# A change to a kernel

A Trainium2 kernel in Tile. Each change is traced through the code before it is run; then its result is given, and at the end why.

## The inputs

From the reference program:

~~~python
D_MODEL = 1024
BATCH = 1
SEQ = 512
DEPTH = 2
MLA_HEADS = 8
MLA_NOPE_DIM = 128
MLA_ROPE_DIM = 64
MLA_V_DIM = 128
MLA_Q_RANK = 384
MLA_KV_RANK = 256
ROPE_THETA = 10000.0
SWA_Q_HEADS = 16
SWA_KV_HEADS = 4
SWA_HEAD_DIM = 64
WINDOW = 128
REL_BUCKETS = 32
REL_MAX_DIST = 128
D_FF = 4 * D_MODEL
BLOCK = 128
LN_EPS = 1e-5
RMS_EPS = 1e-6
kernel_name = 'yoco_mla_swa_sink_t5_deepnorm'
_drawn_inputs = setup_inputs
def setup_inputs(seed: int = 0) -> dict:
    key = jax.random.key(seed)
    ks = jax.random.split(key, 20)
    n_a = DEPTH // 2
    n_b = DEPTH - n_a
    beta = (8 * DEPTH) ** -0.25
    f32 = jnp.float32
    def nrm(k, shape, fan_in, gain=1.0):
        return jax.random.normal(k, shape, f32) * (gain * fan_in ** -0.5)
    in_w = MLA_Q_RANK + MLA_KV_RANK + MLA_ROPE_DIM
    kv_k = nrm(ks[8], (D_MODEL, 1, SWA_KV_HEADS * SWA_HEAD_DIM), D_MODEL)
    kv_v = nrm(ks[9], (D_MODEL, 1, SWA_KV_HEADS * SWA_HEAD_DIM), D_MODEL, beta)
    return {
        'x': jax.random.normal(ks[0], (BATCH, SEQ, D_MODEL), f32),
        'mla_w_in': nrm(ks[1], (n_a, D_MODEL, in_w), D_MODEL),
        'mla_g_q': 1.0 + 0.05 * jax.random.normal(ks[2], (n_a, MLA_Q_RANK), f32),
        'mla_g_kv': 1.0 + 0.05 * jax.random.normal(ks[3], (n_a, MLA_KV_RANK), f32),
        'mla_w_uq': nrm(ks[4], (n_a, MLA_Q_RANK, MLA_HEADS, MLA_NOPE_DIM + MLA_ROPE_DIM), MLA_Q_RANK),
        'mla_w_uk': nrm(ks[5], (n_a, MLA_KV_RANK, MLA_HEADS, MLA_NOPE_DIM), MLA_KV_RANK),
        'mla_w_uv': nrm(ks[6], (n_a, MLA_KV_RANK, MLA_HEADS, MLA_V_DIM), MLA_KV_RANK, beta),
        'mla_w_o': nrm(ks[7], (n_a, MLA_HEADS * MLA_V_DIM, D_MODEL), MLA_HEADS * MLA_V_DIM, beta),
        'kv_w_shared': jnp.concatenate([kv_k, kv_v], axis=1).reshape(D_MODEL, 2 * SWA_KV_HEADS * SWA_HEAD_DIM),
        'swa_w_q': nrm(ks[10], (n_b, D_MODEL, SWA_Q_HEADS * SWA_HEAD_DIM), D_MODEL),
        'swa_sinks': 0.5 * jax.random.normal(ks[11], (n_b, SWA_Q_HEADS), f32),
        'swa_w_o': nrm(ks[12], (n_b, SWA_Q_HEADS * SWA_HEAD_DIM, D_MODEL), SWA_Q_HEADS * SWA_HEAD_DIM, beta),
        'rel_bias': 0.5 * jax.random.normal(ks[13], (REL_BUCKETS, SWA_Q_HEADS), f32),
        'mlp_w_up': nrm(ks[14], (DEPTH, D_MODEL, D_FF), D_MODEL),
        'mlp_w_down': nrm(ks[15], (DEPTH, D_FF, D_MODEL), D_FF, beta),
        'ln_mix_g': 1.0 + 0.05 * jax.random.normal(ks[16], (DEPTH, D_MODEL), f32),
        'ln_mix_b': 0.02 * jax.random.normal(ks[17], (DEPTH, D_MODEL), f32),
        'ln_mlp_g': 1.0 + 0.05 * jax.random.normal(ks[18], (DEPTH, D_MODEL), f32),
        'ln_mlp_b': 0.02 * jax.random.normal(ks[19], (DEPTH, D_MODEL), f32),
    }
def setup_inputs(seed=0):
    import zlib
    import numpy as np
    out = dict(_drawn_inputs(seed))
    spreads = {}
    factors = {'mla_g_q': 8.0, 'mla_g_kv': 8.0, 'mla_w_uk': 2.722, 'swa_sinks': 22.926, 'rel_bias': 4.223}
    for name, (base, spread) in spreads.items():
        noise = np.random.default_rng([zlib.crc32(name.encode()), seed]).standard_normal(out[name].shape)
        drawn = base * np.exp(spread * noise) if base else spread * noise
        out[name] = __import__('jax').numpy.asarray(drawn.astype(out[name].dtype))
    for name, factor in factors.items():
        out[name] = (out[name] * factor).astype(out[name].dtype)
    return out
~~~

## The kernel

This version passes the check below. Parts that the changes do not touch are left out, as marked.

~~~python
import math
from contextlib import ExitStack
import numpy as np
import concourse.bass as bass
from concourse import mybir
F32 = mybir.dt.float32
F32R = mybir.dt.float32r
AF = mybir.ActivationFunctionType
ALU = mybir.AluOpType
PSUM = bass.MemoryType.PSUM
DRAM = bass.MemoryType.DRAM
P = 128
D = 1024
S = 512
NT = S // P
KD = D // P
QR, KVR = 384, 256
H = 8
NOPE, ROPE = 128, 64
FF = 4096
NFF = 4
SQH, SKVH, SHD = 16, 4, 64
GRP = SQH // SKVH
ALPHA = math.sqrt(2.0)
MLA_SCALE = (NOPE + ROPE) ** -0.5
SWA_SCALE = SHD ** -0.5
NEG = -3.0e38
LN_EPS, RMS_EPS = 1e-5, 1e-6
BANDW = 384
POOL_O, POOL_SO = (0, 2), (0, 1, 2, 6, 7)
WARM = 9
ON_POOL = ("w_h", "w_o", "w_sq", "w_so")
# ... lines 33 to 39 stand in the diff
    with ExitStack() as top:
        cp = top.enter_context(tc.tile_pool(name="cp", bufs=1))
        wp = top.enter_context(tc.tile_pool(name="wp", bufs=1))
        xp = top.enter_context(tc.tile_pool(name="xp", bufs=1))
        sp = top.enter_context(tc.tile_pool(name="sp", bufs=1))
        xtok = top.enter_context(tc.tile_pool(name="xtok", bufs=1))
        ps = top.enter_context(tc.tile_pool(name="ps", bufs=1, space=PSUM))
        dr = top.enter_context(tc.tile_pool(name="dr", bufs=1, space=DRAM))
        in_order = [False]
        class Ordered:
            def __init__(self, engine):
                self.engine = engine
            def __getattr__(self, name):
                f = getattr(self.engine, name)
                if not in_order[0]:
                    return f
                return lambda *args, **kw: tc.keep_in_program_order(f(*args, **kw))
        class Engines:
            vector, scalar, gpsimd = Ordered(core.vector), Ordered(core.scalar), Ordered(core.gpsimd)
            def __getattr__(self, name):
                return getattr(core, name)
        nc = Engines()
        n_names = [0]
        lo, hi = slice(0, 64), slice(64, 128)
        def nm(s):
            n_names[0] += 1
            return f"{s}_{n_names[0]}"
        def bank(cols=512, tag="mm", bufs=6):
            return ps.tile([P, cols], F32, tag=tag, bufs=bufs, name=nm(tag), padded_shape=[P, 512])
        def tbank():
            return bank(512, "tr", 2)
        def f32(ap):
            return ap.bitcast(F32)
        def split(dst_h, dst_l, src, engine=None, keep=False):
            high = nc.scalar.activation(dst_h, src, AF.Copy)
            if keep:
                pe(high)
            with behind(state.pop("open", None)):
                low = (engine or nc.vector).tensor_sub(dst_l, src, f32(dst_h))
            if pinned[0] and engine is None:
                pe(low)
            return high, low
# ... lines 82 to 85 left out
        def behind(pair):
            both = ExitStack()
            for ins in pair or ():
# ... lines 89 to 93 left out
        def group(dst, pairs, first=True, last=True, **kw):
            for i, (st, mv) in enumerate(pairs):
# ... lines 96 to 110 left out
        def queue(name, ap, low=nc.vector, after=None):
            index = len(stream)
            def make(pieces=1, between=None):
                cols = ap.shape[-1]
                raw = at_hand.pop(index) if index in at_hand else raw_tile()
                wh, wl = tiles_of_weights()
                for j in range(pieces):
# ... lines 118 to 123 left out
                    with behind((state[after],) if after else None):
                        state["plain"] = split(wh[:, c], wl[:, c], raw[:, c], low)
                return wh, wl
            def fetch(raw):
# ... lines 128 to 130 left out
            fetchers[index] = fetch
            stream.append((name, make))
            off_ring.append(False)
        def aside_of(i):
# ... lines 135 to 138 left out
            pair = mp.tile([P, 2, 1024], F32R, tag=tag, bufs=bufs, name=nm("w_" + tag))
            return pair[:, 0], pair[:, 1]
        mlp_pool = [None]
        def queue_seven(name, key, chunk):
# ... lines 143 to 155 left out
            def grown(a, jp, *more, aside=None):
                wh, wl = tiles_of_weights(aside)
                after = None
                if aside and not early:
                    after = state.pop("plain", None)
                elif (key, a, jp, bool(more)) == ("U", "b", 0, True):
                    after = state.get("s4")
                elif (key, a, more) == ("U", "a", (1, 0)):
                    after = state.pop(("s2", jp), None)
# ... lines 165 to 168 left out
                if more:
# ... lines 170 to 173 left out
                    if aside:
                        later.append(add_more)
# ... lines 176 to 193 left out
            def alone(jp, aside=None):
# ... lines 195 to 197 left out
                with behind(state["plain"] if aside else state.pop("f1", None) if key == "D" else None):
# ... lines 199 to 209 left out
            def add(n, asides=(None, None)):
                for jp, aside in enumerate(asides):
                    make = (lambda jp=jp, aside=aside: of[n](jp, aside)) if aside else (lambda jp=jp: of[n](jp))
                    stream.append((name, make))
                    off_ring.append(aside is not None)
# ... lines 215 to 230 left out
        for h in range(1, H):
            if h == 4:
                queue("w_uv", io["w_uv"][1])
            queue("w_h", io["w_h"][h], nc.gpsimd, {1: "cq", 2: "q", 3: "qr"}.get(h))
# ... lines 235 to 242 left out
        def mlp_stream(l):
            holds.append(len(stream) + 2)
# ... lines 245 to 250 left out
            preloads.append(add["U", 0].preload)
            for i, (which, q, n) in enumerate(steps_of()):
# ... lines 253 to 258 left out
            ends.append(len(stream))
# ... lines 260 to 282 left out
        def weights(name):
# ... lines 284 to 291 left out
            got, wh, wl = ready.pop(i)
# ... lines 293 to 298 left out
        class Feat:
# ... lines 300 to 305 left out
            def turn(self, t):
# ... lines 307 to 316 left out
        def load_x(k, n):
            at = k // 4, slice(k % 4, k % 4 + n)
            src, high, low = xraw[at[0]][:, at[1], :], x0.hs[at[0]][:, at[1], :], x0.ls[at[0]][:, at[1], :]
            if k > 1:
                fetch_x(k, n, nc.sync)
            if k == 0:
                pe(nc.vector.tensor_copy(high, src))
                state["open"] = (nc.vector.tensor_sub(low, src, f32(high)),)
                pe(*state["open"])
                return
            with behind(state["plain"] if k == 1 else None):
                split(high, low, src)
# ... lines 329 to 374 left out
        def load_gb(which, l):
            if which == "mix":
# ... lines 377 to 408 left out
        def layer_norm(t, gb, dst=None, last=False):
# ... lines 410 to 414 left out
            while t == 0 and later:
                with behind((state["rs"],)):
                    later.pop(0)()
# ... lines 418 to 441 left out
        class TokMajor:
# ... lines 443 to 451 left out
            def part(self, t, kp):
                while len(self.w) <= kp:
                    self.w.append(weights(self.name))
                if t not in self.b:
                    self.b[t] = bank()
                self.group(self.b[t], t, kp, self.w[kp])
                self.done.add((t, kp))
                if kp == 3:
                    self.evac(t, slice(0, 512), self.b[t])
            def finish(self, gb=None, dst=None, early=None, gb_at=None):
                for kp in range(4):
                    for t in range(NT):
                        if (t, kp) not in self.done:
                            self.part(t, kp)
                    if kp == gb_at:
                        gb = gb()
                if gb is not None:
                    ws = [weights(self.name) for _ in range(4)]
                    if callable(gb):
                        gb = gb()
                    for t in range(NT):
                        b = bank()
                        for kp in range(4):
                            self.group(b, t, kp, ws[kp])
                        pinned[0] = True
                        with tc.high_priority():
                            self.evac(t, slice(512, D), b)
                        with tc.high_priority():
                            layer_norm(t, gb, dst)
                        prepare(early[t])
                        pinned[0] = False
                        if t in (1, 2):
                            with tc.high_priority():
                                dst.turn(t - 1)
                else:
                    bs = [bank() for _ in range(NT)]
                    for kp in range(4):
                        w = weights(self.name)
                        for t in range(NT):
# ... lines 491 to 497 stand in the diff
                if u + ahead < n:
                    scores(*units[u + ahead])
                target = total * (u + ahead + 1) / (n + ahead)
                while at < len(fill) and (spent < target or fill[at][1] <= u) and fill[at][2] <= u:
                    fill[at][3]()
                    spent += fill[at][0]
                    at += 1
# ... lines 505 to 512 stand in the diff
                f[3]()
            for f in rest:
                f()
            for u in range(n, n + lag):
                if (u - lag) % per == per - 1:
                    mix(units[u - lag][0])
        stats = [None] * NT
        def count(t, c):
            n = 256 if t == NT - 1 else 512
            if stats[t] is None:
                stats[t] = sp.tile([P, D // n, 6], F32, tag="bn", bufs=4, name=nm("bn"), padded_shape=[P, 4, 6])
            for i in range(c.start // n, c.stop // n):
                pin(nc.vector.bn_stats(stats[t][:, i, :], xs[t][:, i * n : (i + 1) * n]))
                if i == 0:
                    m2 = stats[t][:, 0, 2:3]
                    pin(nc.vector.tensor_scalar(m2, m2, LN_EPS * D, None, ALU.add))
        def add_scaled(t, c, b):
            pin(nc.vector.scalar_tensor_tensor(xs[t][:, c], xs[t][:, c], ALPHA, b, ALU.mult, ALU.add))
        def add_plain(t, c, b):
            nc.vector.tensor_add(xs[t][:, c], b, xs[t][:, c])
        def add_scaled_last(t, c, b):
            add_scaled(t, c, b)
            count(t, c)
        def add_last(t, c, b):
            add_plain(t, c, b)
            count(t, c)
        def feat_major(src, w, dst, cols=slice(0, S), ks=range(KD)):
            wh, wl = w
            for k in ks:
                kc = slice(k * P, (k + 1) * P)
                group(dst, three(wh[:, kc], wl[:, kc], src.h(k, cols), src.l(k, cols)), k == 0, k == KD - 1)
        def begin(src, names, evacs, between):
            state["hold"] = first_v + 1
            ws = [weights(name) for name in names]
            def products(half_):
                late = []
                for w, evac in zip(ws, evacs):
                    cols = slice(half_ * 256, half_ * 256 + 256)
                    b = bank(256)
                    feat_major(src, w, b, cols)
                    late.append((evac, cols, b))
                return late
            late = products(0)
            for i, f in enumerate(between):
                with tc.high_priority():
                    src.turn(NT - 2 + i)
# ... lines 559 to 584 left out
        class XFactors(Factors):
# ... lines 586 to 595 left out
            def turn(self, t):
                half_, tk = t // 2, slice(t % 2 * P, (t % 2 + 1) * P)
                if t == NT - 1:
                    self.b = self.scratch()
                    with tc.issue_after(self.low[1].ins):
# ... lines 601 to 604 left out
                for n in range(2):
                    pt = tbank().rearrange("p (a b) -> p a b", a=4)
                    pts.append(pt)
# ... lines 608 to 610 left out
                    if half_ == 0:
                        high = self.part(n + 1, 0)[:, :, tk]
                        nc.scalar.activation(high, pt, AF.Copy)
                    nc.scalar.activation(f32(self.xf[half_][:, n, :, tk]), pt, AF.Copy)
                    if half_ == 0:
                        nc.vector.tensor_sub(self.part(n + 1, 1)[:, :, tk], pt, f32(high))
                if half_ == 1:
# ... lines 618 to 622 left out
                    self.low = split(self.part(5, 0)[:, :, tk], self.part(5, 1)[:, :, tk], self.a[:, :, tk], keep=True)
                if t == NT - 1:
                    for i in (1, 0):
                        tk = slice(i * P, (i + 1) * P)
                        if i == 0:
                            with tc.issue_after(self.low[1].ins):
# ... lines 629 to 631 left out
            def rest(self):
# ... lines 633 to 639 left out
        def mlp(src, gb, dst, mp, layer):
            u2 = [mp.tile([P, 512], F32, name=nm("u2")) for _ in range(2)]
# ... lines 642 to 645 left out
            class Block:
# ... lines 647 to 660 left out
                def up(self, n):
                    w = [weights("up")]
                    if (self.q, n) == (0, 5):
                        src.rest()
                    w.append(weights("up"))
                    for j in range(4):
                        self.up_part(n, j, w[j // 2])
                        if j % 2:
                            self.up_out(n, j // 2)
                            if j == 3:
                                self.up_end(n)
                        if (self.q, n) == (0, 1) and j in (0, 3):
                            with tc.high_priority():
                                src.turn(NT - 2 + j // 3)
                def up_part(self, n, j, w):
                    b = self.bank(("U", {3: 3}.get(n) or own_bank[n]), j // 2)
# ... lines 677 to 684 left out
                def up_end(self, n):
                    done = {6: "a11", 7: "a21", 4: "a22"}.get(n)
                    if done:
                        with behind(state.get("first") if self.q == 0 and n in (7, 4) else None):
                            nc.scalar.activation(self.g[done], self.g[done], AF.Relu)
                            nc.scalar.activation(self.g[done], self.g[done], AF.Square)
                def up_out(self, n, i):
                    pairs = slice(2 * i, 2 * i + 2)
                    of = lambda key: self.banks[("U", key), i].rearrange("p (a b) -> p a b", a=2)
                    first = state.get("first") if self.q == 0 and n in (7, 4) else None
# ... lines 695 to 698 left out
                    elif n == 2:
                        with behind(state.pop("s4", None) if i == 1 else None):
# ... lines 701 to 714 left out
                def factor(self, n):
                    f = mp.tile([P, 2, 4, 256], F32R, tag="fac", bufs=3, name=nm("fac"))
                    g = [self.g.get(a) for a in ("a11", "a12", "a21", "a22")]
                    pair = split(f[:, 0], f[:, 1], self.down.sum(n, *g))
                    if (self.q, n) == (0, 1):
                        state["f1"] = state["first"] = pair
                    self.fac[n] = f
                def down_(self, n):
                    w = [weights("down") for _ in range(2)]
                    f = self.fac.pop(n)
                    key = {3: 5}.get(n) or own_bank[n]
# ... lines 726 to 738 left out
                def down_out(self, n, t, b):
                    add = add_scaled if self.q == 0 else add_plain
                    if n == 1 and self.q == 0:
                        nc.vector.tensor_copy(u2[t], b)
                    elif n in (1, 6):
                        nc.vector.tensor_add(u2[t], b, u2[t])
# ... lines 745 to 754 left out
            class LastBlock(Block):
# ... lines 756 to 761 left out
                def fetch(self, n):
# ... lines 763 to 770 left out
                        for m in (1, 5, 6) if n == 1 else (n,):
                            self.raw[m] = [quad[:, 2 * jp : 2 * jp + 2] for jp in range(2)]
                    for jp in range(2):
                        pe(nc.sync.dma_start(self.raw[n][jp], of[jp]))
                def grow(self, n, r, c):
                    for jp in range(2):
                        nc.gpsimd.dma_start(self.raw[n][jp], self.chunk(r, c, jp), accum_op=ALU.add)
                def high(self, n, jp):
                    if n in (5, 3):
                        pair = tiles_of_weights()
                    else:
                        both = xp.tile([P, 2, 1024], F32R, tag="xt", bufs=8, name=nm("wx"))
                        pair = both[:, 0], both[:, 1]
                    self.w[n][jp] = pair
                    nc.scalar.activation(pair[0], self.raw[n][jp].rearrange("p a b -> p (a b)"), AF.Copy)
                def low(self, n, jp, engine):
                    wh, wl = self.w[n][jp]
                    engine.tensor_sub(wl, self.raw[n][jp].rearrange("p a b -> p (a b)"), f32(wh))
                def sum_up(self, n):
                    self.vs = getattr(self, "vs", {})
                    self.vs[n] = self.down.sum(n, *[self.g.get(a) for a in ("a11", "a12", "a21", "a22")])
                def factor_high(self, n):
                    if n in (1, 2, 4, 6):
                        self.sum_up(n)
                    self.fac[n] = f = mp.tile([P, 2, 4, 256], F32R, tag="fac", bufs=3, name=nm("fac"))
                    nc.scalar.activation(f[:, 0], self.vs[n], AF.Copy)
                def factor_low(self, n):
                    f = self.fac[n]
                    nc.vector.tensor_sub(f[:, 1], self.vs[n], f32(f[:, 0]))
                def into_bank(self, key, t, src):
                    nc.scalar.activation(self.bank(("D", key), t), src, AF.Copy)
                def copy_out(self, key, t, to):
                    nc.scalar.activation(to, self.bank(("D", key), t), AF.Copy)
                def times(self, n, t, key):
                    self.product(self.bank(("D", key), t), self.fac[n], t, self.w[n], False)
                def tops(self, t):
                    nc.vector.tensor_add(xs[t][:, lows], self.bank(("D", 2), t), u2[t])
                    count(t, lows)
# ... lines 809 to 815 stand in the diff
                    self.mv[t] = mv = sp.tile([P, 2], F32, tag="mv", bufs=4, name=nm("mv"))
                    nc.vector.bn_aggr(mv, stats[t])
                    stats[t] = None
                    self.r[t] = rsqrt_of(mv[:, 1:2])
                def centre(self, t):
                    x = xs[t]
                    nc.vector.scalar_tensor_tensor(x, x, self.mv[t][:, 0:1], self.gb[0], ALU.subtract, ALU.mult)
                def scale(self, t):
                    nc.scalar.activation(xs[t], xs[t], AF.Copy, scale=self.r[t])
                def shift(self, t):
                    nc.gpsimd.tensor_add(xs[t], xs[t], self.gb[1])
                    if dst is None:
                        pe(nc.sync.dma_start(out[t * P : (t + 1) * P, :], xs[t]))
                def low_right(self, t):
                    take(2 + t, highs, self.bank(("D", 1), t))
                    count(2 + t, highs)
                def low_left(self, t, i=0, n=1):
                    c = slice(i * 512 // n, (i + 1) * 512 // n)
                    b = self.ends[t, i]
                    self.product(b, self.fac[4], t, self.w[4], False, c)
                    nc.vector.tensor_add(xs[2 + t][:, c], b, u2[t][:, c])
                    count(2 + t, c)
                def fill_end(self, t, i=0, n=1):
                    c = slice(i * 512 // n, (i + 1) * 512 // n)
                    self.ends[t, i] = b = bank(512 // n)
                    nc.scalar.activation(b, xs[2 + t][:, c], AF.Copy)
                def run(self, gb):
                    plan = []
                    def at(time, f, *args):
                        plan.append((time, len(plan), lambda: f(*args)))
                    def up_half(n, i):
                        w = weights("up")
                        for j in (2 * i, 2 * i + 1):
                            self.up_part(n, j, w)
                    def vectors():
                        self.gb = gb()
                    pool, vector = nc.gpsimd, nc.vector
                    state["hold"] = state["next"]
                    end = dst is None
                    for i, (n, start) in enumerate(((6, -17.3), (7, -11.5), (4, -5.8))):
                        for half_ in range(2):
                            at(start + 2.9 * half_, up_half, n, half_)
                            at(start + 2.9 * half_ + 3.1, self.up_out, n, half_)
# ... lines 859 to 877 stand in the diff
                    at(-5.9, self.low, 2, 0, pool)
                    at(-5.0, self.low, 2, 1, pool)
                    at(-5.9, self.fetch, 4)
# ... lines 881 to 894 stand in the diff
                    at(3.2, self.sum_up, 5)
                    at(4.5, self.factor_high, 5)
                    at(5.4, self.times, 2, 0, 2)
                    at(5.5, self.factor_low, 5)
                    at(5.5, self.copy_out, 1, 0, u2[0])
                    at(6.2, self.copy_out, 1, 1, u2[1])
# ... lines 901 to 914 stand in the diff
                        at(11.2 + jp, self.high, 4, jp)
# ... lines 916 to 934 stand in the diff
                    at(19.7, self.copy_out, 5, 0, xs[0][:, highs])
                    at(19.8, self.factor_low, 7)
                    at(20.4, self.fill_end, 0)
                    at(20.9, self.low, 4, 0, vector)
                    at(20.9, self.low, 4, 1, vector)
                    at(21.8, self.times, 6, 0, 1)
                    at(22.0, self.copy_out, 5, 1, xs[1][:, highs])
                    for i in range(1 + end):
                        at(22.1, self.fill_end, 1, i, 1 + end)
                    at(22.6, self.factor_high, 4)
# ... lines 945 to 953 stand in the diff
                    at(30.2, self.copy_out, 1, 0, u2[0])
                    at(31.0, self.low_right, 0)
                    at(31.1, self.scale, 1)
                    at(32.1, self.shift, 1)
                    at(32.2, self.low_left, 0)
                    at(34.4, self.moments, 2)
                    at(34.5, self.centre, 2)
                    at(34.6, self.times, 7, 1, 1)
                    at(36.0, self.copy_out, 1, 1, u2[1])
                    at(36.0, self.scale, 2)
                    at(36.1, self.low_right, 1)
                    at(37.1, self.shift, 2)
                    if end:
                        parts = []
                        at(36.2, lambda: parts.extend(last_tokens(self.gb)))
                        for i in range(2):
                            at(38.0 + i, self.low_left, 1, i, 2)
                        at(40.0, lambda: last_norm(self.gb, *parts))
                    else:
# ... lines 973 to 979 stand in the diff
                        at(39.0, self.moments, 3)
                        at(39.1, self.centre, 3)
                        at(39.2, self.scale, 3)
                        at(39.3, self.shift, 3)
                        at(39.4, next_weights, 1)
                    for _, _, f in sorted(plan, key=lambda x: x[:2]):
                        f()
            blocks = [(LastBlock if q == NFF - 1 else Block)(q) for q in range(NFF)]
            last = blocks[NFF - 1]
            steps = list(steps_of())
            at = {}
            for i, (which, q, n) in enumerate(steps):
                if which == "D":
                    i_q = steps.index(("U", q, {1: 6, 2: 2}.get(n, 4)))
                    end = ("U", q + 1, {2: 2, 3: 2}.get(n, 6))
                    i_last = steps.index(end) - 1 if end in steps else len(steps) - 1
                    at.setdefault(i_q if (q, n) == (0, 1) else max(min(i - 2, i_last), i_q), []).append((q, n))
            for i, (which, q, n) in enumerate(steps):
                if which == "U":
                    blocks[q].up(n)
                else:
                    blocks[q].down_(n)
                for q_, n_ in sorted(at.get(i, ()), key=lambda x: [y[2] for y in steps if y[0] == "D" and y[1] == x[0]].index(x[1])):
                    blocks[q_].factor(n_)
            in_order[0] = True
            last.run(gb)
            in_order[0] = False
        sums = {(l, n, jp): dr.tile([P, 1040], F32, name=nm("sums")) for l in range(2) for n in (7, 4) for jp in range(2)}
        def sum_of(l, n, jp):
            return sums[l, n, jp][:, 0:1024].rearrange("p (a b) -> p a b", a=2)
        def sum_quarters(i, l, jp):
            chunk = down(l, NFF - 1)
            if i == 0:
                pe(nc.sync.dma_start(sum_of(l, 7, jp), chunk(1, 1, jp)))
            elif i == 1:
                nc.gpsimd.dma_start(sum_of(l, 7, jp), chunk(0, 1, jp), accum_op=ALU.add)
            elif i == 2:
                pe(nc.sync.dma_start(sum_of(l, 4, jp), sum_of(l, 7, jp)))
            else:
                r = (0, 1)[i - 3]
                nc.gpsimd.dma_start(sum_of(l, 4, jp), chunk(r, 0, jp), accum_op=ALU.add)
        ed = dr.tile([SQH, BANDW], F32, name="ed")
        band = dr.tile([SQH, P, 256], F32, name="band")
        with tc.tile_pool(name="mla", bufs=1) as mp:
# ... lines 1024 to 1036 left out
            cq.append(mp.tile([P, 2, S], F32R, name="cq2"))
# ... lines 1038 to 1057 left out
            def normed_t(nrm, fs, g, dst):
                for f in fs:
# ... lines 1060 to 1062 left out
                    high, low = dst[f] if isinstance(dst[f], tuple) else (dst[f][:, 0, :], dst[f][:, 1, :])
                    state["cq"] = nc.scalar.activation(high, pt, AF.Copy, scale=g[:, f : f + 1])
                    nc.vector.scalar_tensor_tensor(low, pt, g[:, f : f + 1], f32(high), ALU.mult, ALU.subtract)
# ... lines 1066 to 1109 left out
            for t in range(NT):
                with tc.high_priority():
                    kvn.append(normed(kvb[t], KVR))
# ... lines 1113 to 1122 left out
            for t in range(NT):
# ... lines 1124 to 1141 left out
                with tc.high_priority():
                    qn.append(normed(qb[t], QR))
            v_h, v_l = [], []
            def values_in():
                v_h.append(xp.tile([P, NT, S], F32R, tag="xt", bufs=8, name=nm("vh")))
                v_l.append(xp.tile([P, NT, S], F32R, tag="xt", bufs=8, name=nm("vl")))
# ... lines 1148 to 1174 left out
            def pair_rotary(hp):
# ... lines 1176 to 1179 left out
                for j, own in enumerate((lo, hi)):
                    state["qr"] = nc.scalar.activation(qr[j][own, :], pt[own, :], AF.Copy)
                for j, (own, other) in enumerate(((lo, hi), (hi, lo))):
# ... lines 1183 to 1212 left out
            def scores(h, i):
# ... lines 1214 to 1252 left out
            def turn(h, i):
# ... lines 1254 to 1270 left out
                split(
                    pth[:, : i + 1, c], ptl[:, : i + 1, c], pt[:, : (i + 1) * P].rearrange("p (a b) -> p a b", b=P)
                )
            def mix(h):
                vh, vl = v_h[h // 4], v_l[h // 4]
                vc = slice((h % 4) * P, (h % 4 + 1) * P)
                pth, ptl = heads[h]["pt"]
                b = bank()
                for kb in range(NT):
                    c = slice(kb * P, S)
                    group(
                        b[:, c], three(vh[:, kb, vc], vl[:, kb, vc], pth[:, kb, c], ptl[:, kb, c]),
                        kb == 0, kb == NT - 1,
                    )
                split(oh[h // 4][:, h % 4, :], ol[h // 4][:, h % 4, :], b)
            proj = TokMajor(Pair(oh, ol), add_scaled_last, "w_o")
            w1 = []
            def values_first():
                w1.append(weights("w_uv"))
                values_in()
            fill = []
            for h in range(2, H):
                if h == 4:
                    fill.append((0, 99, -9, values_first))
                    for t in range(NT):
                        fill.append((1.3, 17, -9, lambda t=t: values(w1[0], t)))
                fill.append((1.3, 4 * h - AHEAD_S - 1, -9, lambda h=h: head_keys(h)))
                if h % 2 == 0:
                    fill.append((0.9, 4 * h - AHEAD_S - 1, -9, lambda h=h: pair_rotary(h // 2)))
                fill.append((2.0, 4 * h - AHEAD_S - 1, -9, lambda h=h: head_queries(h)))
            fill.append((0, 99, -9, fetch_next))
            fill.append((0, 99, -9, load_x_tokens))
            for t in range(2):
                for kp in range(3):
                    fill.append((1.3, 99, max(8 * kp + 10, 29 * t), lambda t=t, kp=kp: proj.part(t, kp)))
                    if t == kp == 0:
                        fill.append((0, 99, 17, preloads[0]))
            head_keys(1)
# ... lines 1309 to 1315 stand in the diff
        def fetch_two(i, room):
            for j in range(2):
                fetchers[i + j](room[:, j, :])
        fetch_two(first_o + 6, gp.tile([P, 2, 1024], F32, tag="gb", bufs=1, name=nm("raw2")))
        gb = lambda: load_gb("mix", 0)
        x2 = Feat()
        with tc.tile_pool(name="mlp0", bufs=1) as mp:
            mlp_pool[0] = mp
            state["hold"] = holds[0]
            x1 = XFactors(mp)
            proj.finish(gb, x1, (0, 2, 0, 2), 1)
            mlp(x1, lambda: load_gb("mlp", 0), x2, mp, 0)
        mlp_pool[0] = None
        with tc.tile_pool(name="swa", bufs=1) as mp:
            khh = [mp.tile([P, S], F32R, name=nm("skh")) for _ in range(SKVH)]
            kll = [mp.tile([P, S], F32R, name=nm("skl")) for _ in range(SKVH)]
            def keys(m, cols, b):
                sides = [(2 * m + a, own, to) for a, own in enumerate((lo, hi)) for to in (lo, hi)]
                for j, own, to in sides:
                    nc.scalar.activation(khh[j][to, cols], b[own, :], AF.Copy)
                for j, own, to in sides:
                    nc.vector.tensor_sub(kll[j][to, cols], b[own, :], f32(khh[j][own, cols]))
            vv, dv = [mp.tile([P, NT - 1, SKVH, P], F32R, name=nm("vv")) for _ in range(2)]
            wv = []
            vb = {}
            room = [z[:, i, :] for z in [mp.tile([P, 2, 256], F32, tag="o", bufs=2, name=nm("vf")) for _ in range(2)] for i in range(2)]
            def values(t, half_):
                if len(wv) <= half_:
                    wv.append(weights("w_v"))
                if half_ == 0:
                    vb[t] = bank(256)
                tk = slice(t * P, (t + 1) * P)
                for k in range(4 * half_, 4 * half_ + 4):
                    wh, wl = wv[half_]
                    c = slice(k % 4 * 256, (k % 4 + 1) * 256)
                    group(vb[t], three(x2.h(k, tk), x2.l(k, tk), wh[:, c], wl[:, c]), k == 0, k == 7)
            def values_out(t):
                heads_of = lambda z: z.rearrange("p (j d) -> p j d", j=4)
# ... lines 1354 to 1388 left out
            def query_parts(m, cols, b):
                if qs[2 * m] is None:
                    qs[2 * m : 2 * m + 2] = [mp.tile([P, S], F32R, tag="q", bufs=4, name=nm("q")) for _ in range(2)]
                for a, (own, other) in enumerate(((lo, hi), (hi, lo))):
# ... lines 1393 to 1397 left out
            def scores(h, _):
# ... lines 1399 to 1404 left out
                for n2 in range(2):
                    b = bank().rearrange("p (a b) -> p a b", a=2)
                    bs.append(b)
# ... lines 1408 to 1444 left out
            def turn(h, _):
# ... lines 1446 to 1462 left out
            def mix(h):
# ... lines 1464 to 1466 left out
                def both(st, high, low):
                    return [(st[:, j, :], high), (st[:, j, :], low)]
                for n2 in range(2):
# ... lines 1470 to 1485 left out
                    low = mp.tile([64, 2, 2, P], F32, tag="low", bufs=1, name=nm("low"))
                    with behind((sinks[min(h + 4, SQH - 1)],) if n2 else None):
                        nc.scalar.activation(low, parts[hi], AF.Copy)
                    for a, to in enumerate((lo, hi)):
                        with behind((recips[min(h + 4, SQH - 1)],) if n2 else None):
                            nc.vector.tensor_add(
                                o[to, n2, :].rearrange("p (n q) -> p n q", n=2),
                                parts[lo, :, a, :], low[:, :, a, :],
# ... lines 1494 to 1498 left out
            fill = []
            for m in range(2, 8):
                for part in range(2):
                    fill.append((2.6, 2 * m - AHEAD_B - 3 + part, -9, lambda m=m, part=part: queries(m, part)))
                if m == 2:
                    for t in range(2, NT):
                        fill.append((2.6, 0, -9, lambda t=t: more_values(t)))
# ... lines 1506 to 1512 left out
            fill.append((0, 11, 11, hold_back))
            for t, kp, u in ((0, 0, 11), (0, 1, 12), (1, 0, 14), (1, 1, 14), (2, 0, 14), (2, 1, 14), (0, 2, 15), (1, 2, 16), (2, 2, 16)):
                if (t, kp) == (0, 1):
                    fill.append((0, 12, 12, fetch_fourth))
                if (t, kp) == (0, 2):
                    fill.append((0, 15, 15, go_on))
                if (t, kp) == (1, 0):
                    fill.append((0, 13, 13, lambda: fetch_two(
                        first_so + 6, xp.tile([P, 2, 1024], F32, tag="xt", bufs=8, name=nm("raw2"))
                    )))
                fill.append((1.3 if t < 2 else 0, u, u, lambda t=t, kp=kp: proj.part(t, kp)))
            fill.append((0, 16, 16, preloads[1]))
# ... lines 1525 to 1531 left out
            run_steps([(h, 0) for h in range(SQH)], AHEAD_B, scores, turn, mix, fill, 2, 2, [])
        gb = lambda: load_gb("mix", 1)
        with tc.tile_pool(name="mlp1", bufs=1) as mp:
# ... lines 1535 to 1634 left out
~~~

## The check

Each version is built for the chip and then run in the instruction-level simulator with its race detector on. The run must end, and the outputs must be finite and agree with the reference within bounds. A version can fail by a data race, a semaphore race, a deadlock, NaN or inf, wrong values, a read of memory that it has not written, or a refusal by the build. The simulator fills memory that was never written with NaN and refuses most reads of bytes that still belong to an earlier tile. Tile gives a tile its slot at its first write; tiles of one tag take their slots in the order in which the code first writes them, while other ready work may be reordered; a deadlock over slots is found when the kernel is built.

## Change 1, to the kernel above

~~~diff
--- before.py
+++ after.py
@@ -33,7 +33,6 @@
 STEPS = "U'1 D5 U'2 D3 U'5 D6 D7 U'3 D4 U'6 U'7 U'4 D'1 D'2"
 FIRST_STEPS, LAST_STEPS = "U'1 U'2 U'5 U'3 U'6 U'7 U'4 D'1 D'2", "U'1 D5 U'2 D3 U'5 D6 D7 U'3 D4"
 AHEAD_S, AHEAD_B = 3, 2
-SUMS_FROM = 4
 C_MASK, C_COS, C_SIN = 0, 512, 768
 C_ALL = 1024
 def build(tc, core, io, out):
@@ -491,7 +490,7 @@
                             self.group(bs[t], t, kp, w)
                     for t in range(NT):
                         self.evac(t, slice(512, D), bs[t])
-        def run_steps(units, ahead, scores, turn, mix, fill, per, lag, rest, todo=()):
+        def run_steps(units, ahead, scores, turn, mix, fill, per, lag, rest, todo={}):
             total = sum(f[0] for f in fill)
             n, spent, at = len(units), 0.0, 0
             for u in range(-ahead, n):
@@ -505,8 +504,8 @@
                 if u < 0:
                     continue
                 turn(*units[u])
-                if todo and u >= SUMS_FROM:
-                    todo.pop(0)()
+                for f in todo.get(u, ()):
+                    f()
                 if u >= lag and (u - lag) % per == per - 1:
                     mix(units[u - lag][0])
             for f in fill[at:]:
@@ -809,7 +808,6 @@
                 def norm_top(self, t):
                     take(t, highs, self.bank(("D", 1), t))
                     count(t, highs)
-                    self.moments(t)
                 def moments(self, t):
                     self.mv = getattr(self, "mv", {})
                     self.r = getattr(self, "r", {})
@@ -859,19 +857,19 @@
                     for time in (-17.2, -14.3, -11.4):
                         at(time, prepare, 1)
                     at(-17.9, self.fetch, 1)
-                    at(-17.8, self.fetch, 2)
-                    at(-17.7, self.fetch, 3)
+                    at(-12.8, self.fetch, 2)
+                    at(-1.5, self.fetch, 3)
                     at(-16.1, self.high, 1, 0)
                     at(-15.1, self.high, 1, 1)
                     at(-15.0, self.low, 1, 0, pool)
                     at(-14.0, self.low, 1, 1, pool)
                     at(-13.0, self.factor_high, 2)
                     at(-12.9, self.grow, 5, 0, 1)
-                    at(-10.4, self.high, 2, 0)
+                    at(-6.4, self.high, 2, 0)
                     at(-9.2, self.up_end, 6)
                     at(-7.1, self.factor_high, 1)
                     at(-6.0, self.high, 2, 1)
-                    at(-6.0, self.factor_low, 1)
+                    at(-5.4, self.factor_low, 1)
                     for t in range(2):
                         at(-8.0, pool.tensor_sub, xs[t][:, lows], xs[t][:, lows], u2[t])
                         at(-1.0, pool.tensor_sub, xs[2 + t][:, highs], xs[2 + t][:, highs], xs[t][:, highs])
@@ -881,14 +879,14 @@
                     at(-4.8, self.up_end, 7)
                     at(-4.0, self.factor_low, 2)
                     for t in range(2):
-                        at(-2.7, self.into_bank, 1, t, u2[t])
+                        at(-6.5, self.into_bank, 1, t, u2[t])
                     at(0.1, vectors)
-                    at(-1.4, self.high, 5, 0)
-                    at(-0.3, self.low, 5, 0, pool)
+                    at(1.4, self.high, 5, 0)
+                    at(1.6, self.low, 5, 0, pool)
                     at(0.0, self.times, 1, 0, 1)
-                    at(0.4, self.high, 5, 1)
-                    at(0.5, self.low, 5, 1, pool)
-                    at(1.0, self.up_end, 4)
+                    at(1.5, self.high, 5, 1)
+                    at(1.7, self.low, 5, 1, pool)
+                    at(0.3, self.up_end, 4)
                     at(2.8, self.times, 1, 1, 1)
                     for t in range(2):
                         at(3.1, self.into_bank, 2, t, xs[t][:, lows])
@@ -901,14 +899,14 @@
                     at(6.3, self.grow, 6, 1, 1)
                     at(6.7, self.sum_up, 3)
                     for jp in range(2):
-                        at(6.8 + jp, self.high, 3, jp)
+                        at(4.6 + 1.7 * jp, self.high, 3, jp)
                     at(8.2, self.times, 2, 1, 2)
                     for t in range(2):
                         at(8.9, self.into_bank, 5, t, xs[t][:, highs])
                     at(9.1, self.tops, 0)
                     at(10.1, self.factor_high, 3)
-                    at(10.2, self.low, 3, 0, vector)
-                    at(10.3, self.low, 3, 1, vector)
+                    at(5.8, self.low, 3, 0, vector)
+                    at(7.5, self.low, 3, 1, vector)
                     at(10.4, self.fetch, 7)
                     at(10.9, self.times, 5, 0, 5)
                     for jp in range(2):
@@ -916,19 +914,19 @@
                     at(12.9, self.factor_low, 3)
                     at(13.3, self.factor_high, 6)
                     at(13.6, self.times, 5, 1, 5)
-                    at(14.0, self.tops, 1)
+                    at(16.0, self.tops, 1)
                     at(15.5, lambda: add_plain(2, highs, self.bank(("D", 5), 0)))
-                    at(14.4, self.high, 7, 0)
-                    at(15.4, self.high, 7, 1)
-                    at(15.5, self.low, 7, 0, pool)
-                    at(16.5, self.low, 7, 1, pool)
+                    at(16.7, self.high, 7, 0)
+                    at(17.7, self.high, 7, 1)
+                    at(19.1, self.low, 7, 0, pool)
+                    at(20.5, self.low, 7, 1, pool)
                     at(16.2, self.factor_low, 6)
                     at(16.3, self.times, 3, 0, 5)
-                    at(16.5, self.high, 6, 0)
-                    at(17.4, self.sum_up, 7)
-                    at(17.5, self.high, 6, 1)
-                    at(17.8, self.low, 6, 0, pool)
-                    at(18.8, self.low, 6, 1, pool)
+                    at(13.4, self.high, 6, 0)
+                    at(18.65, self.sum_up, 7)
+                    at(13.5, self.high, 6, 1)
+                    at(14.7, self.low, 6, 0, pool)
+                    at(16.9, self.low, 6, 1, pool)
                     at(18.6, lambda: add_plain(3, highs, self.bank(("D", 5), 1)))
                     at(18.7, self.factor_high, 7)
                     at(19.0, self.times, 3, 1, 5)
@@ -945,9 +943,11 @@
                     at(23.7, self.factor_low, 4)
                     at(24.5, self.times, 6, 1, 1)
                     at(25.0, self.norm_top, 0)
+                    at(25.1, self.moments, 0)
                     at(26.8, self.centre, 0)
                     at(27.2, self.times, 7, 0, 1)
                     at(28.0, self.norm_top, 1)
+                    at(29.2, self.moments, 1)
                     at(28.1, self.scale, 0)
                     at(29.1, self.shift, 0)
                     at(29.7, self.centre, 1)
@@ -973,7 +973,7 @@
                         def next_weights(n):
                             state["hold"] = max(state["hold"], state["next"])
                             prepare(n)
-                        at(22.7, next_weights, 2)
+                        at(29.8, next_weights, 2)
                         at(33.0, dst.turn, 0)
                         at(37.0, dst.turn, 1)
                         at(38.0, self.low_left, 1)
@@ -1309,7 +1309,11 @@
             pair_rotary(0)
             state["hold"] = hold
             head_queries(1)
-            todo = [lambda i=i, l=l, jp=jp: sum_quarters(i, l, jp) for i in range(5) for l in range(2) for jp in range(2)]
+            todo = {}
+            for l, when in enumerate((((2, 2), (4, 6), (9, 9), (10, 12), (15, 17)), ((3, 3), (8, 14), (18, 18), (19, 21), (24, 26)))):
+                for i, pair in enumerate(when):
+                    for jp in range(2):
+                        todo.setdefault(pair[jp], []).append(lambda i=i, l=l, jp=jp: sum_quarters(i, l, jp))
             run_steps([(h, i) for h in range(H) for i in range(NT)], AHEAD_S, scores, turn, mix, fill, NT, 2,
                       [lambda kp=kp: proj.part(2, kp) for kp in range(2)], todo)
         gp = top.enter_context(tc.tile_pool(name="gp", bufs=1))
~~~

### Trace

1. The diff, in order.
 - `SUMS_FROM` goes. `run_steps` takes `todo={}` and runs `todo.get(u, ())`; this touches the issue order of the DRAM `sums` DMAs.
 - `norm_top` loses `self.moments(t)`; tags `bn`, `mv`.
 - `fetch` 2 and 3 move later (sync queue). `high(2,0)` and `factor_low(1)` move.
 - `into_bank(1)` moves from -2.7 to -6.5 (PSUM tag `mm`, 6 slots; `u2`).
 - `high`/`low` of 5 and `up_end(4)` move.
 - `high`/`low` of 3 move earlier (weight tiles, raw 3).
 - `tops(1)` goes from 14.0 to 16.0. 6 and 7 swap order in tag `xt`; `sum_up(7)` goes to 18.65.
 - `moments` 0 and 1 get their own entries. `next_weights(2)` goes from 22.7 to 29.8. `todo` becomes a dictionary.

2. `todo`. Layer 0 gets `(2,2),(4,6),(9,9),(10,12),(15,17)`, layer 1 gets `(3,3),(8,14),(18,18),(19,21),(24,26)`. Units run u = 0..31, so the largest key, 26, is reached and all 20 calls are made. For (l=0, jp=0) the order is i=0 at 2, i=1 at 4, i=2 at 9, i=3 at 10, i=4 at 15. For (l=1, jp=1) it is 3, 14, 18, 21, 26. Both are increasing in i.
 Can an accumulate meet unfinished bytes? The Trainium skill's DMA page says that an accumulate must wait for the earlier DMA's semaphore. Here each access is to the tile `sums[l, n, jp]`, so Tile orders i=0→1→2→3→4. The order `sum_of(l,7)` written, accumulated, copied to `sum_of(l,4)`, accumulated is kept. The lambdas bind `i`, `l`, `jp` as defaults. The second `run_steps` passes no `todo` and gets the empty dictionary, which is only read. The loop variable `f` in `run_steps` is not carried into `fill[at][3]()`. Closed.

3. `fetch`. The plan is sorted by time, then by index. Old order was 1, 2, 3, 4, 7; the new one is 1 (-17.9), 2 (-12.8), 4 (-5.9), 3 (-1.5), 7 (10.4). The tag and depth of the quad stand in omitted lines. Lifetimes can still be compared. Quad 1 also serves 5 and 6 (`for m in (1, 5, 6) if n == 1`) and lives to `low(6,1)`, now 16.9 and formerly 18.8. The raw tiles of 2 end at `low(2,1)`, -5.0. Quad 3 ends at `low(3,1)`, now 7.5 and formerly 10.3. The raw tiles of 4 end at 20.9.
 Could the passing code run with two slots? Quad 1 stays to `low(6,1)`, so 3 and 7 would share the other slot. Then 7 would wait for `low(3,1)`, formerly at 10.3 on the vector queue, which stands before its fetch at 10.4. So two slots are enough.
 In the new order 1 and 3 take the two; 7 takes quad 3's after 7.5, earlier than 10.4. Quad 3's release is issued before its taker, so no cycle there.

4. Data order of each weight.
 - n=2: fetch -12.8, `high` -6.4 and -6.0, `low` -5.9 and -5.0, `times` 5.4.
 - n=5: `grow` at -12.9 follows `low(1,1)` at -14.0; `high` 1.4 and 1.5; `low` 1.6 and 1.7; `grow(6)` at 6.3, after both; `times` 10.9.
 - n=3: fetch -1.5, `high` 4.6 and 6.3 (4.6 + 1.7), `low` 5.8 and 7.5, `times` 16.3.
 - n=6: `grow` 6.3, `high` 13.4 and 13.5, `low` 14.7 and 16.9, `times` 21.8.
 - n=7: fetch 10.4, `high` 16.7 and 17.7, `low` 19.1 and 20.5, `times` 27.2.
 Every `high` sets `self.w[n][jp]` before its `low` reads it. No `grow` overtakes a reader of the shared quad. Closed.

5. Slots for those weights. Tag `xt` (8) takes 1,1,2,2,4,4,6,6 and then 7,7. At 16.7, quarters 1 and 2 have ended (`times(1,1)` 2.8, `times(2,1)` 8.2), so 7 has free slots even if all eight were filled. At `dst.turn(0)`, 33.0, only 4 and 7 are still to be read, as before the change.
 Quarters 5 and 3 use `tiles_of_weights`. The last `up_half` is at -2.9. Does 3 at 4.6 instead of 6.8 need more pairs? The four pairs 5,5,3,3 were all live together from 7.8 to 13.6 in the old plan too, so the peak is not raised, and no new weight is taken between 4.6 and 6.8. `next_weights(2)` at 29.8 allocates later, when 5 and 3 are finished at 19.0. Closed.

6. Factors and sums. `factor_high(1)` is at -7.1, `factor_low(1)` at -5.4, and `times(1,0)` at 0.0. `sum_up(7)` at 18.65 precedes `factor_high(7)` at 18.7; the orders of sums (2,1,5,3,6,7,4) and of tag `fac` are unchanged. `up_end(4)` at 0.3: the second `up_out(4)` is at -5.8 + 2.9 + 3.1 = 0.2, so it still comes first, narrowly. `sum_up(5)` at 3.2 follows.

7. `into_bank(1, t, u2[t])` at -6.5. Who writes `u2` last? `down_out` of earlier blocks, before `run`. The pool subtraction at -8.0 only reads `u2`. The next write is `copy_out(1,0,u2[0])` at 5.5. So the value copied is the same at -6.5 as at -2.7.
 Bank slots: the D1 banks are now first written before those of `up_half(4)` at -5.8 if key 4 opens new ones. `times` shows D keys 1, 2 and 5, with 6 and 7 going into 1; the U keys come from `own_bank`, which is left out. If `own_bank` also steers U6 and U7 into one key, the live banks are two of that key, two of D1 and two for U4, which is six of six. U4 could also wait for the release at `up_out(7,1)`, -5.5, which depends on PE work that is already issued. A further live U pair cannot be excluded from the printed lines, and then D1 on the scalar queue could stall; the deciding lines are left out.

8. Accumulation bits. D1 is seeded by the scalar engine and `times` passes `False`. The Trainium skill's PSUM page says that ScalarE writes leave `has_written` alone and that a matmul without `first_mm` overwrites where the bit is clear. So does D1 now land in a bank with clear bits? The seeds for D2 and D5 already landed in slots freed by up or down products in the passing code, and so did D1. The earlier seed draws on that same six-slot set, last used by up products or by full-width down products. Whether each half-bank group leaves all its columns set is in `up_part`'s omitted lines; nothing printed shows a slot with clear bits. The point stays a residual risk, not a finding.

9. `tops(1)` at 16.0. It reads bank D2,1 (complete after `times(2,1)` at 8.2) and `u2[1]` (`copy_out` at 6.2; next write at 36.0), and writes `xs[1]` lows. `into_bank(2)` read those lows at 3.1. D2,1 is then released at 16.0, before `fill_end(0)` at 20.4. D1+D2+D5 is at most six banks up to there, with no bank opened between 14.0 and 16.0. `add_plain(2, highs)` at 15.5 touches other columns and another tile. Closed.

10. `moments`. For t=0: `norm_top` 25.0, `moments` 25.1, `centre` 26.8, `scale` 28.1. For t=1: 28.0, 29.2, 29.7, 31.1. `stats[t]` is complete when aggregated (lows from `tops`, highs from `norm_top`), and `mv[t]`, `r[t]` exist before `centre` and `scale`. t=2 and 3 already call `moments` separately or use the `last_norm` path. Each moment is called once, so `stats[t] = None` is not read again. Closed.

11. Weighing. Every moved read still follows its writer, and slot peaks in `xt`, `fac`, the weight tiles and the raw quads are not raised. The riskiest access is the early D1 seed at -6.5: its value is closed by the absence of any `u2` write before 5.5, its bank by the count of six under the likely sharing of keys. If something fails, a slot deadlock there comes first, and wrong sums from clear bits second. The forecast is a pass.

Verdict before the run: it passes the check (chance of passing: 77 in 100).

### Result

The version passed the check.

## Why change 1 passed

A near version produced NaN or inf:

~~~text
NonfiniteError: sums_30_176 has 131072 nan elements, 100%
~~~

From that version to this one (the hunks that bear on the fault; 6 others are left out):

~~~diff
--- before.py
+++ after.py
@@ -505,6 +505,6 @@
                     continue
                 turn(*units[u])
-                if todo and u % 3 == 2:
-                    todo.pop(0)()
+                for f in todo.get(u, ()):
+                    f()
                 if u >= lag and (u - lag) % per == per - 1:
                     mix(units[u - lag][0])
@@ -1310,5 +1310,9 @@
             state["hold"] = hold
             head_queries(1)
-            todo = [lambda i=i, l=l, jp=jp: sum_quarters(i, l, jp) for i in range(5) for l in range(2) for jp in range(2)]
+            todo = {}
+            for l, when in enumerate((((2, 2), (4, 6), (9, 9), (10, 12), (15, 17)), ((3, 3), (8, 14), (18, 18), (19, 21), (24, 26)))):
+                for i, pair in enumerate(when):
+                    for jp in range(2):
+                        todo.setdefault(pair[jp], []).append(lambda i=i, l=l, jp=jp: sum_quarters(i, l, jp))
             run_steps([(h, i) for h in range(H) for i in range(NT)], AHEAD_S, scores, turn, mix, fill, NT, 2,
                       [lambda kp=kp: proj.part(2, kp) for kp in range(2)], todo)
~~~

The dropped-call risk sits in `todo`, and `for f in todo.get(u, ()):` with the unit tables closes it. The tables hold 2 × 5 × 2 = 20 calls, the largest key is 26, and u reaches 31. For each l and jp the units rise with i, so each buffer's copies and accumulates keep their order. The kernel before the change also made all 20: `u >= SUMS_FROM` pops once per unit from u = 4, giving 28 chances.

The near version popped one call only where `u % 3 == 2`: u = 2, 5, …, 29, ten calls. With i outermost these were four for i=0, four for i=1 and the two layer-0 calls of i=2. The layer-1 copies into `sum_of(1, 4, jp)` and every i=3 and i=4 call were left in the list. Those two buffers were never written, or accumulated into. The message counts 131072 = 128 × 1024 elements, exactly the slice `[:, 0:1024]` of a `[P, 1040]` tile, all NaN. The name `sums_30_176` does not give the key, but the ten calls wrote every other tile of `sums`, so it is one of the two tiles `sums[1, 4, jp]`. The deciding rule is the check's: memory never written holds NaN. `sum_of(0, 4, jp)` was copied but lacked its two accumulated chunks; that gives finite, wrong values, which this message does not report.

The trace in hindsight. The forecast was right. Step 2 decided it, by counting 20 calls with a largest key of 26 against u = 0..31 and checking that units rise with i. Step 3 infers at least three quad slots although the quad's tag and depth are left out. Step 3 infers the quad slots although the quad's tag and depth are left out. Step 7's "six of six" banks guesses `own_bank`, and step 8 leaves the `has_written` state to left-out lines. The pass settles, for this check, that the build found no slot deadlock from the earlier D1 seed and that its sums stayed within bounds; it does not settle the bits on a chip.

To carry over. When a list of deferred DMA calls is drained by a loop, count the turns that meet the drain condition against the list's length, and check that each buffer's first write comes before its accumulates.
